# A change to a kernel

A Trainium2 kernel in Tile for eight cores. Each change is traced through the code before it is run; then its result is given, and at the end why.

## The inputs

From the reference program:

~~~python
D_MODEL = 1024
BATCH = 1
SEQ = 512
DEPTH = 1
GRID_W = 64
NA_HEADS = 8
NA_HEAD_DIM = 64
NA_WIN_H_MAX = 8
NA_WIN_W = 16
NA_WIDTH = NA_HEADS * NA_HEAD_DIM
MLA_HEADS = 8
MLA_Q_RANK = 384
MLA_KV_RANK = 256
MLA_NOPE_DIM = 64
MLA_ROPE_DIM = 32
MLA_V_DIM = 64
MLA_WIDTH = MLA_HEADS * MLA_V_DIM
ROPE_BASE = 10000.0
Q_BLOCK = 128
MIX_WIDTH = NA_WIDTH + MLA_WIDTH
IN_PROJ_WIDTH = 3 * NA_WIDTH + MLA_Q_RANK + MLA_KV_RANK + MLA_ROPE_DIM
PEER_HEADS = 8
PEER_N_KEYS = 128
PEER_N_EXPERTS = PEER_N_KEYS * PEER_N_KEYS
PEER_KEY_DIM = 256
PEER_TOPK = 16
PEER_CHUNK = 128
PLE_DIM = 256
DN_ALPHA = float((2 * DEPTH) ** 0.25)
DN_BETA = float((8 * DEPTH) ** -0.25)
LN_EPS = 1e-5
kernel_name = "hybrid_na_mla_peer_deepnorm_block"
_drawn_inputs = setup_float32
def setup_float32(seed: int = 0) -> dict:
    key = jax.random.key(0)
    ks = jax.random.split(key, 24)
    f32 = jnp.float32
    nrm = lambda k, shape, sc: jax.random.normal(k, shape, f32) * sc
    D = D_MODEL
    qd = MLA_NOPE_DIM + MLA_ROPE_DIM
    return {
        "x": nrm(ks[0], (BATCH, SEQ, D), 1.0),
        "p": nrm(ks[1], (DEPTH, BATCH, SEQ, PLE_DIM), 1.0),
        "emb_ln_g": 1.0 + nrm(ks[2], (D,), 0.02),
        "emb_ln_b": nrm(ks[3], (D,), 0.02),
        "w_in": nrm(ks[4], (DEPTH, D, IN_PROJ_WIDTH), D ** -0.5),
        "mla_q_norm_g": 1.0 + nrm(ks[5], (DEPTH, MLA_Q_RANK), 0.02),
        "mla_kv_norm_g": 1.0 + nrm(ks[6], (DEPTH, MLA_KV_RANK), 0.02),
        "w_uq": nrm(ks[7], (DEPTH, MLA_Q_RANK, MLA_HEADS * qd), MLA_Q_RANK ** -0.5),
        "w_ukv": nrm(ks[8], (DEPTH, MLA_KV_RANK, MLA_HEADS * (MLA_NOPE_DIM + MLA_V_DIM)), MLA_KV_RANK ** -0.5),
        "na_rpb": nrm(ks[9], (DEPTH, NA_HEADS, 2 * NA_WIN_H_MAX - 1, 2 * NA_WIN_W - 1), 0.5),
        "w_o": nrm(ks[10], (DEPTH, MIX_WIDTH, D), MIX_WIDTH ** -0.5 * DN_BETA),
        "ln1_g": 1.0 + nrm(ks[11], (DEPTH, D), 0.02),
        "ln1_b": nrm(ks[12], (DEPTH, D), 0.02),
        "peer_w_q": nrm(ks[13], (DEPTH, D, PEER_HEADS * PEER_KEY_DIM), D ** -0.5),
        "peer_sub_keys": nrm(ks[14], (DEPTH, 2, PEER_N_KEYS, PEER_KEY_DIM // 2), (PEER_KEY_DIM // 2) ** -0.5),
        "peer_u": nrm(ks[15], (DEPTH, PEER_N_EXPERTS, D), D ** -0.5),
        "peer_v": nrm(ks[16], (DEPTH, PEER_N_EXPERTS, D), DN_BETA * PEER_HEADS ** -0.5),
        "ple_w": nrm(ks[17], (DEPTH, PLE_DIM, D), PLE_DIM ** -0.5 * DN_BETA),
        "ple_gate_w": nrm(ks[18], (DEPTH, D, D), D ** -0.5),
        "ple_gate_b": nrm(ks[19], (DEPTH, D), 0.02),
        "ln2_g": 1.0 + nrm(ks[20], (DEPTH, D), 0.02),
        "ln2_b": nrm(ks[21], (DEPTH, D), 0.02),
    }
def setup_float32(seed=0):
    import zlib
    import numpy as np
    out = dict(_drawn_inputs(seed))
    spreads = {}
    factors = {'mla_q_norm_g': 8.0,
     'mla_kv_norm_g': 8.0,
     'ple_gate_b': 28.182,
     'ln2_g': 8.746,
     'ln2_b': 8.128,
     'na_rpb': 4.672}
    for name, (base, spread) in spreads.items():
        noise = np.random.default_rng([zlib.crc32(name.encode()), seed]).standard_normal(out[name].shape)
        drawn = base * np.exp(spread * noise) if base else spread * noise
        out[name] = __import__('jax').numpy.asarray(drawn.astype(out[name].dtype))
    for name, factor in factors.items():
        out[name] = (out[name] * factor).astype(out[name].dtype)
    return out
def setup_inputs():
    return {k: jnp.asarray(v).astype(jnp.bfloat16) for k, v in setup_float32(0).items()}
~~~

## The kernel

This version passes the check below.

~~~python
import ml_dtypes
import numpy as np
import concourse.bass as bass
import concourse.tile as tile
from concourse import mybir
from concourse.kernels.custom_comms.mesh import tile_mesh_allgather_device, tile_mesh_alltoall_device
BF = mybir.dt.bfloat16
HF = mybir.dt.float16
F32 = mybir.dt.float32
I32 = mybir.dt.int32
AF = mybir.ActivationFunctionType
ALU = mybir.AluOpType
AX = mybir.AxisListType
GROUPS = [list(range(8))]
ALL = ("core_a", "core_b", "hbm")
ALPHA = float(2 ** 0.25)
EPS = 1e-5
NEG = -1.0e30
AG = "R P F -> S P R F"
def input_shard_spec():
    return {
        "x": (None, ALL, None),
        "p": (None, None, ALL, None),
        "na_rpb": (None, ALL, None, None),
        "w_uq": (None, None, ALL),
        "w_ukv": (None, None, ALL),
        "peer_w_q": (None, None, ALL),
        "peer_u": (None, ALL, None),
        "peer_v": (None, ALL, None),
    }
def _rope_tables():
    t = np.arange(512)
    row = (t // 64).astype(np.float32)
    col = (t % 64).astype(np.float32)
    inv = (10000.0 ** (-np.arange(0, 16, 2, dtype=np.float32) / 16)).astype(np.float32)
    ang = np.concatenate([row[:, None] * inv[None], col[:, None] * inv[None]], axis=-1)
    return np.cos(ang).astype(np.float32), np.sin(ang).astype(np.float32)
def _consts():
    cos, sin = _rope_tables()
    cexp = np.repeat(cos, 2, axis=1)
    sexp = np.repeat(sin, 2, axis=1)
    sexp[:, 0::2] *= -1.0
    scale = 96.0 ** -0.5
    cs = np.concatenate([np.full((64, 512), scale, np.float32), cexp.T * scale, sexp.T * scale], axis=0)
    krt = np.concatenate([cexp, sexp], axis=1)
    z = np.zeros((31, 128), np.float32)
    for j in range(31):
        z[j, 78 - j] = 1.0
    q = np.arange(64)
    start = np.clip(q - 8, 0, 48)
    k = np.arange(64)
    ok = (k[None] >= start[:, None]) & (k[None] < start[:, None] + 16)
    mask = np.where(ok, 0.0, NEG).astype(np.float32)
    code = []
    for i in range(16):
        n = 16 if i == 0 else 8 if i == 1 else 5 if i < 4 else 3 if i < 8 else 1
        code += [i * 16 + j for j in range(n)]
    sel = np.zeros((8, 128, 64), np.float32)
    for c in range(8):
        sel[c, (c % 2) * 64 + np.arange(64), np.arange(64)] = 1.0
    return dict(
        sel=sel.reshape(1024, 64).astype(ml_dtypes.bfloat16),
        ident=np.eye(128, dtype=np.float32).astype(ml_dtypes.bfloat16),
        cs=np.ascontiguousarray(cs.astype(np.float32)),
        krt=np.ascontiguousarray(krt.astype(np.float32)),
        z=z.astype(ml_dtypes.bfloat16),
        mask=mask,
        code=np.broadcast_to(np.array(code, np.float32), (128, 54)).copy(),
    )
def kernel(tc, ins, outs):
    nc = tc.nc
    C = {k: nc.inline_tensor(v, name="cst_" + k) for k, v in _consts().items()}
    V, S, T, P, D = nc.vector, nc.scalar, nc.tensor, nc.gpsimd, nc.sync
    PS = bass.MemoryType.PSUM
    def allgather(out, in_):
        tile_mesh_allgather_device(tc, out, in_, AG, replica_groups=GROUPS)
    def alltoall(out, in_):
        tile_mesh_alltoall_device(tc, out, in_, replica_groups=GROUPS)
    PE, DVE, ACT, SP = (mybir.EngineType.PE, mybir.EngineType.DVE, mybir.EngineType.Activation, mybir.EngineType.SP)
    with tc.manual_schedule(engines={PE, DVE, ACT, SP}):
        _body(tc, nc, ins, outs, C, V, S, T, P, D, PS, allgather, alltoall)
def _body(tc, nc, ins, outs, C, V, S, T, P, D, PS, allgather, alltoall):
    pers = tc.alloc_tile_pool(name="pers", bufs=1)
    rA = tc.alloc_tile_pool(name="rA", bufs=1)
    rB = tc.alloc_tile_pool(name="rB", bufs=1)
    rU = tc.alloc_tile_pool(name="rU", bufs=1)
    rC = tc.alloc_tile_pool(name="rC", bufs=1)
    ps = tc.alloc_tile_pool(name="ps", bufs=2, space=PS)
    xo = pers.tile([64, 1024], BF, name="xo")
    D.dma_start(out=xo[:], in_=ins["x"][0, :, :])
    ident = pers.tile([128, 128], BF, name="ident")
    rpb = pers.tile([15, 31], BF, name="rpb")
    D.dma_start(out=rpb[:], in_=ins["na_rpb"][0, 0, :, :])
    zt = rC.tile([31, 128], BF, name="zt")
    D.dma_start(out=zt[:], in_=C["z"][:])
    mask = rC.tile([64, 64], F32, name="mask")
    prow = pers.tile([16, 128], BF, name="prow")
    prow2 = pers.tile([21, 128], BF, name="prow2")
    def load_rows(eng, dst, key, r0, n):
        src = ins[key]
        src = src[:] if len(src.shape) == 1 else src[0, :]
        eng.dma_start(out=dst[r0:r0 + n, :], in_=src.rearrange("(k p) -> k p", p=128))
    load_rows(S, prow, "emb_ln_g", 0, 8)
    S.dma_start(out=ident[:], in_=C["ident"][:])
    load_rows(S, prow, "emb_ln_b", 8, 8)
    mhalf = pers.tile([64, 1], F32, name="mhalf")
    V.memset(mhalf[:], -0.5)
    warm = pers.tile([64, 1], F32, name="warm")
    S.activation(warm[:], mhalf[:], AF.Square)
    for key, r0, n in (("ln1_g", 0, 8), ("ln1_b", 8, 8), ("mla_q_norm_g", 16, 3), ("mla_kv_norm_g", 19, 2)):
        load_rows(S, prow2, key, r0, n)
    wB = rC.tile([128, 8, 672], BF, name="wB")
    for g in range(2):
        D.dma_start(out=wB[:, 4 * g:4 * g + 4, :],
                    in_=ins["w_in"][0, 512 * g:512 * g + 512, 1536:2208].rearrange("(k p) c -> p k c", p=128))
    D.dma_start(out=mask[:], in_=C["mask"][:])
    pid = nc.sync.partition_id()
    wA = rC.tile([128, 8, 192], BF, name="wA")
    def load_wa(j):
        D.dma_start(out=wA[:, :, 64 * j:64 * j + 64],
                    in_=ins["w_in"][0].rearrange("(k p) c -> p k c", p=128)[:, :, bass.ds(pid * 64 + 512 * j, 64)])
    load_wa(0)
    load_wa(1)
    krt = pers.tile([64, 64], F32, name="krt")
    D.dma_start(out=krt[:], in_=C["krt"][bass.ds(pid * 64, 64), :])
    sel = pers.tile([128, 64], BF, name="sel")
    D.dma_start(out=sel[:], in_=C["sel"][bass.ds(pid * 128, 128), :])
    ones = pers.tile([1, 64], BF, name="ones")
    P.memset(ones[:], 1.0)
    kmask = pers.tile([128, 2], I32, name="kmask")
    P.memset(kmask[:, 0:1], -128)
    P.memset(kmask[:, 1:2], -256)
    kidx = pers.tile([128, 128], I32, name="kidx")
    P.iota(kidx[:], pattern=[[1, 128]], base=0, channel_multiplier=0)
    io16 = pers.tile([128, 16, 64], BF, name="io16")
    P.iota(io16[:], pattern=[[1, 16], [0, 64]], base=0, channel_multiplier=0, allow_small_or_imprecise_dtypes=True)
    io2 = pers.tile([128, 128, 2], BF, name="io2")
    P.iota(io2[:], pattern=[[1, 128], [0, 2]], base=0, channel_multiplier=0, allow_small_or_imprecise_dtypes=True)
    identh = pers.tile([128, 128], HF, name="identh")
    V.tensor_copy(identh[:], ident[:])
    def ln_stats(src, st, i):
        V.bn_stats(out=st[:, i, :], in_=src[:, 512 * i:512 * i + 512])
    def ln_apply(src, st, nm, dt):
        mv = pers.tile([64, 2], F32, name=nm + "mv")
        V.bn_aggr(out=mv[:], in_=st[:])
        rs = pers.tile([64, 1], F32, name=nm + "rs")
        V.tensor_scalar(out=rs[:], in0=mv[:, 1:2], scalar1=EPS, scalar2=None, op0=ALU.add)
        P.tensor_tensor(out=rs[:], in0=rs[:], in1=mhalf[:], op=ALU.pow)
        y = pers.tile([64, 1024], dt, name=nm + "y", tag="ly" if nm != "l1" else "l1y")
        V.tensor_scalar(out=y[:], in0=src[:], scalar1=mv[:, 0:1], scalar2=rs[:, 0:1], op0=ALU.subtract, op1=ALU.mult)
        return y
    def affine_rows(y, g, b, nm):
        o = pers.tile([64, 1024], F32, name=nm)
        P.tensor_tensor(out=o[:], in0=y[:], in1=g[:], op=ALU.mult)
        P.tensor_tensor(out=o[:], in0=o[:], in1=b[:], op=ALU.add)
        return o
    def transpose_rows(y, gcol, bcol, nm, dt):
        o = pers.tile([128, 8, 64], dt, name=nm)
        for h, (k0, k1) in enumerate(((0, 5), (5, 8))):
            pt = ps.tile([128, k1 - k0, 64], dt, name="tp")
            for k in range(k0, k1):
                T.transpose(pt[:, k - k0, :], y[:, 128 * k:128 * k + 128], (ident if dt == BF else identh)[0:64, 0:64])
            if h == 0:
                t1 = pers.tile([128, 5, 64], F32, name="t1")
                V.tensor_tensor(out=t1[:], in0=pt[:], in1=gT[:, gcol:gcol + 5].unsqueeze(2).to_broadcast([128, 5, 64]), op=ALU.mult)
                V.tensor_tensor(out=o[:, 0:5, :], in0=t1[:], in1=gT[:, bcol:bcol + 5].unsqueeze(2).to_broadcast([128, 5, 64]), op=ALU.add)
            else:
                for k in range(k0, k1):
                    S.activation(o[:, k, :], pt[:, k - k0, :], AF.Identity, scale=gT[:, gcol + k:gcol + k + 1],
                                 bias=gT[:, bcol + k:bcol + k + 1])
        return o
    est = pers.tile([64, 2, 6], F32, name="est")
    rps = ps.tile([31, 15], BF, name="tp")
    T.transpose(rps[:], rpb[:], ident[0:15, 0:15])
    rpbT = rC.tile([31, 15], BF, name="rpbT")
    ln_stats(xo, est, 0)
    V.tensor_copy(rpbT[:], rps[:])
    ln_stats(xo, est, 1)
    gT = pers.tile([128, 37], F32, name="gT")
    tbp = []
    def tbmm(hb):
        tps = ps.tile([64, 32, 16], F32, name="ut")
        tbp.append(tps)
        for kc in range(32 * hb, 32 * hb + 32):
            T.matmul(tps[:, kc - 32 * hb, 0:15], lhsT=zt[:, 63 - kc:127 - kc], rhs=rpbT[:], start=True, stop=True)
    tbmm(0)
    gps = ps.tile([128, 16], BF, name="tp")
    T.transpose(gps[:], prow[:], ident[0:16, 0:16])
    S.copy(gT[:, 0:16], gps[:])
    y0 = ln_apply(xo, est, "e", HF)
    hTo = transpose_rows(y0, 0, 8, "hTo", HF)
    tbmm(1)
    hTa = rC.tile([128, 8, 8, 64], HF, name="hTa")
    allgather(hTa[:].rearrange("p r k t -> p r (k t)"), hTo[:].rearrange("p k t -> p (k t)"))
    zk = ps.tile([64, 288], F32, name="mm")
    zq = ps.tile([64, 384], F32, name="mm")
    for k in range(8):
        T.matmul(zk[:], lhsT=hTo[:, k, :], rhs=wB[:, k, 384:672], start=(k == 0), stop=(k == 7))
    for k in range(8):
        T.matmul(zq[:], lhsT=hTo[:, k, :], rhs=wB[:, k, 0:384], start=(k == 0), stop=(k == 7))
    wuqb = rC.tile([128, 3, 96], BF, name="wuqb")
    wukvb = rC.tile([128, 2, 128], BF, name="wukvb")
    wuq = rC.tile([128, 3, 128], HF, name="wuq")
    wukv = rC.tile([128, 2, 128], HF, name="wukv")
    cs = rC.tile([128, 512], F32, name="cs")
    wo = rC.tile([128, 8, 1024], BF, name="wo")
    def load_wo(hp, q):
        D.dma_start(out=wo[64 * hp:64 * hp + 64, 4 * q:4 * q + 4, :],
                    in_=ins["w_o"][0, 512 * hp + 256 * q:512 * hp + 256 * q + 256, :].rearrange("(r p) d -> p r d", p=64))
    V.memset(wA[0:1, 0, 128:129], 0.0)
    TB = rC.tile([128, 1024], BF, name="TB")
    for hb in range(2):
        V.tensor_tensor(
            out=TB[0:64, 0:960].rearrange("p (d k) -> p d k", k=64)[:, :, 32 * hb:32 * hb + 32],
            in0=tbp[hb][:, :, 0:15].rearrange("p k d -> p d k"),
            in1=mask[:, 32 * hb:32 * hb + 32].unsqueeze(1).to_broadcast([64, 15, 32]), op=ALU.add)
    load_wa(2)
    D.dma_start(out=wuqb[:], in_=ins["w_uq"][0].rearrange("(k p) c -> p k c", p=128))
    D.dma_start(out=wukvb[:], in_=ins["w_ukv"][0].rearrange("(k p) c -> p k c", p=128))
    D.dma_start(out=cs[:], in_=C["cs"][:])
    crow = rC.tile([64, 768], HF, name="crow")
    P.memset(crow[:, 640:704], 0.0)
    sq = rC.tile([64, 384], F32, name="sq")
    ss = pers.tile([64, 2], F32, name="ss")
    S.activation(sq[:, 0:256], zk[:, 0:256], AF.Square, accum_out=ss[:, 1:2])
    S.activation(sq[:], zq[:], AF.Square, accum_out=ss[:, 0:1])
    rr = pers.tile([64, 2], F32, name="rr")
    krc = rC.tile([64, 32], F32, name="krc")
    krs = rC.tile([64, 32], F32, name="krs")
    kr2 = zk[:, 256:288].rearrange("p (i two) -> p i two", two=2)
    ks2 = krs[:].rearrange("p (i two) -> p i two", two=2)
    sn2 = krt[:, 32:64].rearrange("p (i two) -> p i two", two=2)
    V.tensor_tensor(out=krc[:], in0=zk[:, 256:288], in1=krt[:, 0:32], op=ALU.mult)
    V.tensor_tensor(out=ks2[:, :, 0], in0=kr2[:, :, 1], in1=sn2[:, :, 0], op=ALU.mult)
    V.tensor_tensor(out=ks2[:, :, 1], in0=kr2[:, :, 0], in1=sn2[:, :, 1], op=ALU.mult)
    V.tensor_scalar(out=rr[:, 1:2], in0=ss[:, 1:2], scalar1=1.0 / 256, scalar2=EPS, op0=ALU.mult, op1=ALU.add)
    V.tensor_tensor(out=crow[:, 704:768].rearrange("p (a c) -> p a c", a=2), in0=krc[:].unsqueeze(1).to_broadcast([64, 2, 32]),
                    in1=krs[:].unsqueeze(1).to_broadcast([64, 2, 32]), op=ALU.add)
    V.tensor_scalar(out=rr[:, 0:1], in0=ss[:, 0:1], scalar1=1.0 / 384, scalar2=EPS, op0=ALU.mult, op1=ALU.add)
    P.tensor_tensor(out=rr[:], in0=rr[:], in1=mhalf[:].to_broadcast([64, 2]), op=ALU.pow)
    V.tensor_scalar(out=crow[:, 384:640], in0=zk[:, 0:256], scalar1=rr[:, 1:2], scalar2=None, op0=ALU.mult)
    S.mul(crow[:, 0:384], zq[:], rr[:, 0:1])
    qk = ps.tile([128, 512], F32, name="sc")
    for k in range(8):
        T.matmul(qk[:], lhsT=wA[:, k, 0:128], rhs=hTa[:, :, k, :], start=(k == 0), stop=(k == 7))
    ctp = ps.tile([128, 6, 64], HF, name="tp")
    for k in (3, 4, 5, 0, 1, 2):
        T.transpose(ctp[:, k, :], crow[:, 128 * k:128 * k + 128], identh[0:64, 0:64])
    cTo = rC.tile([128, 6, 64], HF, name="cTo")
    V.tensor_copy(cTo[:], ctp[:])
    QT = [rC.tile([64, 512], HF, name="QTn"), rC.tile([128, 512], HF, name="QTm")]
    KT = [rC.tile([64, 512], HF, name="KTn"), rC.tile([128, 512], HF, name="KTm")]
    vT = rC.tile([128, 512], BF, name="vT")
    Vr = rC.tile([128, 2, 4, 64], BF, name="Vr")
    S.mul(QT[0][:], qk[0:64, :], 0.125)
    V.tensor_copy(KT[0][:], qk[64:128, :])
    cTa = rC.tile([128, 8, 6, 64], HF, name="cTa")
    allgather(cTa[:].rearrange("p r k t -> p r (k t)"), cTo[:].rearrange("p k t -> p (k t)"))
    gps2 = ps.tile([128, 21], BF, name="tp")
    T.transpose(gps2[:], prow2[:], ident[0:21, 0:21])
    S.copy(gT[:, 16:37], gps2[:])
    S.copy(TB[64:128, 64:1024], TB[0:64, 0:960])
    for k in range(3):
        V.tensor_scalar(out=wuq[:, k, 0:96], in0=wuqb[:, k, :], scalar1=gT[:, 32 + k:33 + k], scalar2=None, op0=ALU.mult)
    for k in range(2):
        V.tensor_scalar(out=wukv[:, k, :], in0=wukvb[:, k, :], scalar1=gT[:, 35 + k:36 + k], scalar2=None, op0=ALU.mult)
    sw = wuq[:, :, 96:128].rearrange("p k (i two) -> p k i two", two=2)
    so = wuq[:, :, 64:96].rearrange("p k (i two) -> p k i two", two=2)
    V.tensor_copy(sw[:, :, :, 0], so[:, :, :, 1])
    V.tensor_copy(sw[:, :, :, 1], so[:, :, :, 0])
    V.memset(wo[0:1, 0, 0:1], 0.0)
    load_wo(0, 0)
    load_wo(0, 1)
    load_wo(1, 0)
    load_wo(1, 1)
    bc = {}
    def load_bc(key):
        bc[key] = pers.tile([64, 1024], BF, name="bc_" + key, tag="bc_" + key.replace("emb_ln", "ln2"))
        src = ins[key]
        src = src[:].unsqueeze(0) if len(src.shape) == 1 else src[0:1, :]
        D.dma_start(out=bc[key][:], in_=src.to_broadcast([64, 1024]))
    load_bc("emb_ln_g")
    load_bc("emb_ln_b")
    uT = rB.tile([128, 8, 2048], BF, name="uT", offset=0)
    uview = ins["peer_u"][0].rearrange("(e p) d -> p e d", p=128)
    un = []
    def load_u(g):
        ut = rA.tile([128, 2, 1024], BF, name="un%d" % g, offset=4096 * g)
        D.dma_start(out=ut[:], in_=uview[:, 2 * g:2 * g + 2, :])
        un.append(ut)
    skr = pers.tile([128, 2, 128], BF, name="skr")
    D.dma_start(out=skr[:], in_=ins["peer_sub_keys"][0].rearrange("a k d -> k a d"))
    po = pers.tile([64, 256], BF, name="po")
    D.dma_start(out=po[:], in_=ins["p"][0, 0, :, :])
    gb = pers.tile([1, 1024], BF, name="gb")
    D.dma_start(out=gb[:], in_=ins["ple_gate_b"][0:1, :])
    codef = pers.tile([128, 54], F32, name="codef")
    D.dma_start(out=codef[:], in_=C["code"][:])
    wq = pers.tile([128, 8, 256], BF, name="wq")
    D.dma_start(out=wq[:], in_=ins["peer_w_q"][0].rearrange("(k p) c -> p k c", p=128))
    for g in range(3):
        load_u(g)
    sums = rC.tile([128, 2, 4], F32, name="sums")
    negm = rC.tile([128, 2, 4], F32, name="negm")
    arow = rC.tile([128, 4, 128], BF, name="arow")
    ov = {}
    prt = {}
    ptt = {}
    def score(n):
        hd, i = divmod(n, 4)
        sp = ps.tile([128, 512], F32, name="sc")
        T.matmul(sp[:], lhsT=QT[hd][:, 128 * i:128 * i + 128], rhs=KT[hd][:], start=True, stop=(hd == 1))
        if hd == 0:
            T.matmul(sp[:], lhsT=ident[:], rhs=TB[:, 64 * (7 - 2 * i):64 * (7 - 2 * i) + 512], start=False, stop=True)
        V.tensor_reduce(out=negm[:, hd, i:i + 1], in_=sp[:], axis=AX.X, op=ALU.max, negate=True)
        prt[n] = rC.tile([128, 512], BF, name="pr", bufs=3)
        S.activation(prt[n][:], sp[:], AF.Exp, bias=negm[:, hd, i:i + 1], accum_out=sums[:, hd, i:i + 1])
    def trans(n):
        tp = ps.tile([128, 4, 128], BF, name="tp")
        for kt in range(4):
            T.transpose(tp[:, kt, :], prt[n][:, 128 * kt:128 * kt + 128], ident[:])
        ptt[n] = rC.tile([128, 4, 128], BF, name="PT", bufs=3)
        if n in (1, 4, 6):
            S.copy(ptt[n][:], tp[:])
        else:
            V.tensor_copy(ptt[n][:], tp[:])
    def vrows(hd):
        vp = ps.tile([128, 4, 64], BF, name="tp")
        for kt in range(4):
            T.transpose(vp[:, kt, :], vT[64 * hd:64 * hd + 64, 128 * kt:128 * kt + 128], ident[64 * hd:64 * hd + 64, 64 * hd:64 * hd + 64])
        S.copy(Vr[:, hd, :, :], vp[:])
    def pv(n):
        hd, i = divmod(n, 4)
        if i == 0:
            ov[hd] = ps.tile([128, 4, 64], F32, name="mm")
        for kt in range(4):
            T.matmul(ov[hd][:, i, :], lhsT=ptt[n][:, kt, :], rhs=Vr[:, hd, kt, :], start=(kt == 0), stop=(kt == 3))
        if i == 3:
            V.reciprocal(sums[:, hd, :], sums[:, hd, :])
            V.tensor_tensor(out=arow[:, :, 64 * hd:64 * hd + 64], in0=ov[hd][:],
                            in1=sums[:, hd, :].unsqueeze(2).to_broadcast([128, 4, 64]), op=ALU.mult)
    def mla_proj():
        qm = ps.tile([128, 512], F32, name="mm")
        for k in range(3):
            T.matmul(qm[:], lhsT=wuq[:, k, :], rhs=cTa[:, :, k, :], start=(k == 0), stop=(k == 2))
        km = ps.tile([128, 512], F32, name="ut")
        for k in range(2):
            T.matmul(km[:], lhsT=wukv[:, k, :], rhs=cTa[:, :, 3 + k, :], start=(k == 0), stop=(k == 1))
        V.tensor_copy(KT[1][64:128, :].rearrange("p (r t) -> p r t", r=8), cTa[64:128, :, 5, :])
        V.tensor_tensor(out=QT[1][:], in0=qm[:], in1=cs[:], op=ALU.mult)
        S.copy(KT[1][0:64, :], km[0:64, :])
        S.copy(vT[64:128, :], km[64:128, :])
    vn = ps.tile([64, 512], F32, name="mm")
    for k in range(8):
        T.matmul(vn[:], lhsT=wA[:, k, 128:192], rhs=hTa[:, :, k, :], start=(k == 0), stop=(k == 7))
    S.copy(vT[0:64, :], vn[:])
    score(0)
    score(1)
    vrows(0)
    for n in range(8):
        if n + 2 < 8:
            score(n + 2)
        if n == 1:
            mla_proj()
        trans(n)
        if n == 3:
            vrows(1)
        if n >= 1:
            pv(n - 1)
    pv(7)
    ap = ps.tile([128, 4, 128], BF, name="tp")
    for i in range(4):
        T.transpose(ap[:, i, :], arow[:, i, :], ident[:])
    aT = rC.tile([128, 512], BF, name="aT")
    V.tensor_copy(aT[:].rearrange("p (i t) -> p i t", i=4), ap[:])
    aR = rC.tile([128, 8, 64], BF, name="aR")
    alltoall(aR[:], aT[:].rearrange("p (s t) -> p s t", s=8))
    def utrans(e, eng):
        up = ps.tile([128, 8, 128], BF, name="ut")
        for k in range(8):
            T.transpose(up[:, k, :], un[e // 2][:, e % 2, 128 * k:128 * k + 128], ident[:])
        if eng == 0:
            V.tensor_copy(uT[:, :, 128 * e:128 * e + 128], up[:])
        else:
            S.copy(uT[:, :, 128 * e:128 * e + 128], up[:])
    skp = ps.tile([128, 2, 128], BF, name="tp")
    for a in range(2):
        T.transpose(skp[:, a, :], skr[:, a, :], ident[:])
    skT = pers.tile([128, 2, 128], BF, name="skT")
    S.copy(skT[:], skp[:])
    utrans(0, 0)
    plw = pers.tile([128, 2, 1024], BF, name="plw")
    V.memset(plw[0:1, 0, 0:1], 0.0)
    D.dma_start(out=plw[:], in_=ins["ple_w"][0].rearrange("(k p) c -> p k c", p=128))
    gw = rU.tile([128, 8, 1024], BF, name="gw", offset=0)
    for g in range(4):
        D.dma_start(out=gw[:, 2 * g:2 * g + 2, :],
                    in_=ins["ple_gate_w"][0, 256 * g:256 * g + 256, :].rearrange("(k p) c -> p k c", p=128))
    ppp = ps.tile([128, 2, 64], BF, name="tp")
    for a in range(2):
        T.transpose(ppp[:, a, :], po[:, 128 * a:128 * a + 128], ident[0:64, 0:64])
    pT = pers.tile([128, 2, 64], BF, name="pT")
    V.tensor_scalar(out=pT[:], in0=ppp[:], scalar1=0.5, scalar2=None, op0=ALU.mult)
    for e in range(1, 3):
        utrans(e, e % 2)
    h0 = affine_rows(y0, bc["emb_ln_g"], bc["emb_ln_b"], "hrow")
    r1 = pers.tile([64, 1024], F32, name="r1")
    lst = pers.tile([64, 2, 6], F32, name="lst")
    for n in range(2):
        mx = ps.tile([64, 512], F32, name="mm")
        for r in range(8):
            T.matmul(mx[:], lhsT=aR[:, r, :], rhs=wo[:, r, 512 * n:512 * n + 512], start=(r == 0), stop=(r == 7))
        V.scalar_tensor_tensor(out=r1[:, 512 * n:512 * n + 512], in0=h0[:, 512 * n:512 * n + 512], scalar=ALPHA,
                               in1=mx[:], op0=ALU.mult, op1=ALU.add)
        ln_stats(r1, lst, n)
    for e in range(3, 6):
        utrans(e, 1)
    y1 = ln_apply(r1, lst, "l1", BF)
    h1To = transpose_rows(y1, 16, 24, "h1To", BF)
    h1Ta = pers.tile([128, 8, 8, 64], BF, name="h1Ta")
    allgather(h1Ta[:].rearrange("p r k t -> p r (k t)"), h1To[:].rearrange("p k t -> p (k t)"))
    codei = pers.tile([128, 54], I32, name="codei")
    V.tensor_copy(codei[:], codef[:])
    gp = ps.tile([128, 8, 64], F32, name="tp")
    pp = ps.tile([128, 8, 64], F32, name="tp")
    def gate(d):
        for k in range(8):
            T.matmul(gp[:, d, :], lhsT=gw[:, k, 128 * d:128 * d + 128], rhs=h1To[:, k, :], start=(k == 0), stop=False)
        T.matmul(gp[:, d, :], lhsT=gb[:, 128 * d:128 * d + 128], rhs=ones[:], start=False, stop=True)
        for k in range(2):
            T.matmul(pp[:, d, :], lhsT=plw[:, k, 128 * d:128 * d + 128], rhs=pT[:, k, :], start=(k == 0), stop=(k == 1))
    un3 = rA.tile([128, 2, 1024], BF, name="un3", offset=4096 * 3)
    V.memset(un3[0:1, 0, 0:1], 0.0)
    D.dma_start(out=un3[:], in_=uview[:, 6:8, :])
    un.append(un3)
    for g in range(4, 8):
        load_u(g)
    for d in range(5):
        gate(d)
    qT = pers.tile([128, 2, 512], BF, name="qT")
    Sm = pers.tile([128, 4, 2, 128], F32, name="Sm")
    for a in range(2):
        qp = ps.tile([128, 512], F32, name="mm")
        for k in range(8):
            T.matmul(qp[:], lhsT=wq[:, k, 128 * a:128 * a + 128], rhs=h1Ta[:, :, k, :], start=(k == 0), stop=(k == 7))
        S.copy(qT[:, a, :], qp[:])
        gate(5 + a)
    gate(7)
    th = pers.tile([128, 8, 64], F32, name="th", tag="r1")
    r2 = pers.tile([128, 8, 64], F32, name="r2")
    S.activation(th[:], gp[:], AF.Tanh, scale=0.5)
    for b in range(2):
        sp = ps.tile([128, 2, 2, 128], F32, name="mm")
        for i in range(2):
            for a in range(2):
                T.matmul(sp[:, i, a, :], lhsT=qT[:, a, 256 * b + 128 * i:256 * b + 128 * i + 128], rhs=skT[:, a, :], start=True, stop=True)
        V.scalar_tensor_tensor(out=Sm[:, 2 * b:2 * b + 2].rearrange("p s a k -> p (s a) k").bitcast(I32),
                               in0=sp[:].rearrange("p s a k -> p (s a) k").bitcast(I32), scalar=kmask[:, 0:1],
                               in1=kidx[:].unsqueeze(1).to_broadcast([128, 4, 128]), op0=ALU.bitwise_and, op1=ALU.bitwise_or)
    rC.release()
    rD = tc.alloc_tile_pool(name="rD", bufs=1)
    vts = []
    for g in range(8):
        vg = rA.tile([128, 2, 1024], BF, name="vt%d" % g, offset=4096 * g)
        if g == 0:
            V.memset(vg[0:1, 0, 0:1], 0.0)
        D.dma_start(out=vg[:], in_=ins["peer_v"][0].rearrange("(e p) d -> p e d", p=128)[:, 2 * g:2 * g + 2, :])
        vts.append(vg)
    for key in ("ln2_g", "ln2_b"):
        load_bc(key)
    def vw(e, d):
        return vts[e // 2][:, e % 2, 128 * d:128 * d + 128]
    Hs = rD.tile([128, 16, 512], BF, name="Hs")
    def ustream():
        for e in range(16):
            hp = ps.tile([128, 512], F32, name=("sc", "mm")[e % 2])
            if 1 <= e < 11:
                utrans(5 + e, 1)
            for k in range(8):
                T.matmul(hp[:], lhsT=uT[:, k, 128 * e:128 * e + 128], rhs=h1Ta[:, :, k, :], start=(k == 0), stop=(k == 7))
                if k == 7:
                    S.activation(Hs[:, e, :], hp[:], AF.Gelu)
                yield
    us = ustream()
    def umm(n):
        for _ in range(n):
            next(us, None)
    umm(32)
    V1 = rD.tile([128, 4, 2, 16], F32, name="V1")
    for s in range(4):
        for a in range(2):
            V.max(out=V1[:, s, a, 0:8], in_=Sm[:, s, a, :])
        for a in range(2):
            V.match_replace(out=Sm[:, s, a, :], in_to_replace=V1[:, s, a, 0:8], in_values=Sm[:, s, a, :], imm_value=NEG)
        for a in range(2):
            V.max(out=V1[:, s, a, 8:16], in_=Sm[:, s, a, :])
    cand = rD.tile([128, 4, 54], F32, name="cand")
    off = 0
    for i0, ni, nj in ((0, 1, 16), (1, 1, 8), (2, 2, 5), (4, 4, 3), (8, 8, 1)):
        V.tensor_tensor(out=cand[:, :, off:off + ni * nj].rearrange("p s (i j) -> p s i j", j=nj),
                        in0=V1[:, :, 0, i0:i0 + ni].unsqueeze(3).to_broadcast([128, 4, ni, nj]),
                        in1=V1[:, :, 1, 0:nj].unsqueeze(2).to_broadcast([128, 4, ni, nj]), op=ALU.add)
        off += ni * nj
    V.scalar_tensor_tensor(out=cand[:].bitcast(I32), in0=cand[:].bitcast(I32), scalar=kmask[:, 1:2],
                           in1=codei[:].unsqueeze(1).to_broadcast([128, 4, 54]), op0=ALU.bitwise_and, op1=ALU.bitwise_or)
    CV = rD.tile([128, 4, 16], F32, name="CV")
    for s in range(4):
        V.max(out=CV[:, s, 0:8], in_=cand[:, s, :])
    for s in range(4):
        V.match_replace(out=cand[:, s, :], in_to_replace=CV[:, s, 0:8], in_values=cand[:, s, :], imm_value=NEG)
    for s in range(4):
        V.max(out=CV[:, s, 8:16], in_=cand[:, s, :])
    EG = rD.tile([128, 4, 2, 3, 16], BF, name="EG")
    ex = rD.tile([128, 4, 16], F32, name="ex")
    V.tensor_tensor(out=ex[:], in0=CV[:], in1=CV[:, :, 0:1].to_broadcast([128, 4, 16]), op=ALU.subtract)
    S.activation(ex[:], ex[:], AF.Exp)
    umm(18)
    V.scalar_tensor_tensor(out=th[:], in0=th[:], scalar=1.0, in1=pp[:], op0=ALU.add, op1=ALU.mult)
    V.scalar_tensor_tensor(out=r2[:], in0=h1To[:], scalar=ALPHA, in1=th[:], op0=ALU.mult, op1=ALU.add)
    ki = rD.tile([128, 128], I32, name="ki")
    V.tensor_scalar(out=ki[:], in0=V1[:].rearrange("p s a i -> p (s a i)").bitcast(I32), scalar1=127, scalar2=None, op0=ALU.bitwise_and)
    kb = rD.tile([128, 4, 2, 16], BF, name="kb")
    V.tensor_copy(kb[:].rearrange("p s a i -> p (s a i)"), ki[:])
    ab = rD.tile([128, 2, 64], I32, name="ab")
    cvi = CV[:].rearrange("p s k -> p (s k)").bitcast(I32)
    V.tensor_scalar(out=ab[:, 0, :], in0=cvi, scalar1=4, scalar2=15, op0=ALU.logical_shift_right, op1=ALU.bitwise_and)
    V.tensor_scalar(out=ab[:, 1, :], in0=cvi, scalar1=15, scalar2=None, op0=ALU.bitwise_and)
    abb = rD.tile([128, 2, 64], BF, name="abb")
    V.tensor_copy(abb[:], ab[:])
    es = rD.tile([128, 4], F32, name="es")
    for a in range(2):
        oh = rD.tile([128, 16, 64], BF, name="oh")
        V.tensor_tensor(out=oh[:], in0=abb[:, a, :].unsqueeze(1).to_broadcast([128, 16, 64]), in1=io16[:], op=ALU.is_equal)
        V.tensor_tensor(out=oh[:].rearrange("p i (s k) -> p s i k", s=4), in0=oh[:].rearrange("p i (s k) -> p s i k", s=4),
                        in1=kb[:, :, a, :].unsqueeze(3).to_broadcast([128, 4, 16, 16]), op=ALU.mult)
        for w in (8, 4, 2):
            V.tensor_tensor(out=oh[:, 0:w, :], in0=oh[:, 0:w, :], in1=oh[:, w:2 * w, :], op=ALU.add)
        V.tensor_tensor(out=EG[:, :, :, a, :], in0=oh[:, 0, :].rearrange("p (s k) -> p s k", s=4).unsqueeze(2).to_broadcast([128, 4, 2, 16]),
                        in1=oh[:, 1, :].rearrange("p (s k) -> p s k", s=4).unsqueeze(2).to_broadcast([128, 4, 2, 16]), op=ALU.add)
        if a == 0:
            V.tensor_reduce(out=es[:], in_=ex[:], axis=AX.X, op=ALU.add)
            V.reciprocal(es[:], es[:])
            for u in range(2):
                V.tensor_tensor(out=EG[:, :, u, 2, :], in0=ex[:], in1=es[:].unsqueeze(2).to_broadcast([128, 4, 16]), op=ALU.mult)
    er = rD.tile([128, 8, 48], BF, name="er")
    alltoall(er[:], EG[:].rearrange("p s u a r -> p (s u) (a r)"))
    erc = rD.tile([128, 3, 8, 16], BF, name="erc")
    V.tensor_copy(erc[:], er[:].rearrange("p h (a r) -> p a h r", a=3))
    umm(14)
    ep = ps.tile([128, 3, 64], F32, name="tp")
    for a in range(3):
        T.matmul(ep[:, a, :], lhsT=erc[:, a, :, :].rearrange("p h r -> p (h r)"), rhs=sel[:], start=True, stop=True)
    eT = rD.tile([128, 3, 64], BF, name="eT")
    V.tensor_copy(eT[:], ep[:])
    TA = 40
    TB2 = 64 - TA
    gsp = [rD.tile([128, 128, TA], BF, name="gsa"), rD.tile([128, 128, TB2], BF, name="gsb")]
    grp = [rU.tile([128, 8, 16, TA], BF, name="gra", offset=0), rU.tile([128, 8, 16, TB2], BF, name="grb", offset=256 * TA)]
    def gsend(h):
        alltoall(grp[h][:].rearrange("p r e t -> p r (e t)"), gsp[h][:].rearrange("p (s e) t -> p s (e t)", s=8))
    for ch in range(8):
        E1 = rD.tile([128, 4, 128, 2], BF, name="E1", bufs=3)
        E2 = rD.tile([128, 4, 128, 2], BF, name="E2", bufs=3)
        def tok(a):
            return eT[:, a, 8 * ch:8 * ch + 8].rearrange("p (c t) -> p c t", t=2).unsqueeze(2).to_broadcast([128, 4, 128, 2])
        iob = io2[:].unsqueeze(1).to_broadcast([128, 4, 128, 2])
        V.tensor_tensor(out=E2[:], in0=iob, in1=tok(1), op=ALU.is_equal)
        V.tensor_tensor(out=E1[:], in0=iob, in1=tok(0), op=ALU.is_equal)
        (P if ch in (2, 5) else V).tensor_tensor(out=E2[:], in0=E2[:], in1=tok(2), op=ALU.mult)
        umm(5)
        for b in range(2):
            gp = ps.tile([128, 4, 128], F32, name="ut")
            for t in range(4):
                tt = 4 * b + t
                T.matmul(gp[:, t, :], lhsT=E2[:, tt // 2, :, tt % 2], rhs=E1[:, tt // 2, :, tt % 2], start=True, stop=True)
            h, t0 = (0, 8 * ch + 4 * b) if ch < TA // 8 else (1, 8 * ch + 4 * b - TA)
            S.copy(gsp[h][:, :, t0:t0 + 4].rearrange("p e t -> p t e"), gp[:])
        if ch in (TA // 8 - 1, 7):
            gsend(ch // 7)
    umm(200)
    for h, (t0, n) in enumerate(((0, TA), (TA, TB2))):
        for e in range(16):
            hv = Hs[:, e, :].rearrange("p (r t) -> p r t", r=8)[:, :, t0:t0 + n]
            V.tensor_tensor(out=hv, in0=hv, in1=grp[h][:, :, e, :], op=ALU.mult)
    def hs(e, t0, n):
        return Hs[:, e, :].rearrange("p (r t) -> p r t", r=8)[:, :, t0:t0 + n]
    def exch(nm, n, off):
        a = rB.tile([128, 8, 4, n], BF, name="ys" + nm, offset=off)
        b = rB.tile([128, 8, 4, n], BF, name="yv" + nm, offset=off + 64 * n)
        return a, b
    def send(y):
        alltoall(y[1][:].rearrange("p r d t -> p r (d t)"), y[0][:].rearrange("p r d t -> p r (d t)"))
    ya = [exch("a0", TA, 0), exch("a1", TA, 128 * TA)]
    yb = [exch("b0", TB2, 256 * TA), exch("b1", TB2, 256 * TA + 128 * TB2)]
    yp = [ps.tile([128, 8, TA], F32, name=nm) for nm in ("sc", "sc", "ut", "ut")]
    for e in range(16):
        for d in range(4):
            T.matmul(yp[d][:], lhsT=vw(e, d), rhs=hs(e, 0, TA), start=(e == 0), stop=(e == 15))
    for d in range(4):
        (V.tensor_copy if d % 2 == 0 else S.copy)(ya[0][0][:, :, d, :], yp[d][:])
    send(ya[0])
    for d in range(4):
        yq = ps.tile([128, 8, TA], F32, name="mm")
        for e in range(16):
            T.matmul(yq[:], lhsT=vw(e, 4 + d), rhs=hs(e, 0, TA), start=(e == 0), stop=(e == 15))
        (V.tensor_copy if d % 2 == 0 else S.copy)(ya[1][0][:, :, d, :], yq[:])
    send(ya[1])
    def part_b(h, between=None):
        for d in range(4):
            if d % 2 == 0:
                yq = ps.tile([128, 2, 8, TB2], F32, name="sc")
            for e in range(16):
                T.matmul(yq[:, d % 2, :, :], lhsT=vw(e, 4 * h + d), rhs=hs(e, TA, TB2), start=(e == 0), stop=(e == 15))
            if d == 1 and between is not None:
                between()
            if d % 2 == 1:
                S.copy(yb[h][0][:, :, d - 1:d + 1, :], yq[:].rearrange("p d r t -> p r d t"))
    def sums4(y, h, t0, n):
        red = rD.tile([128, 28 * n], HF, name="red", tag="gsa")
        def part(w, o):
            return red[:, o * 4 * n:(o + w) * 4 * n].rearrange("p (r d t) -> p r d t", r=w, d=4)
        t4, t2, t1 = part(4, 0), part(2, 4), part(1, 6)
        V.tensor_tensor(out=t4, in0=y[:, 0:4], in1=y[:, 4:8], op=ALU.add)
        V.tensor_tensor(out=t2, in0=t4[:, 0:2], in1=t4[:, 2:4], op=ALU.add)
        V.tensor_tensor(out=t1, in0=t2[:, 0:1], in1=t2[:, 1:2], op=ALU.add)
        t = rD.tile([128, 4, n], HF, name="ts%d" % n, bufs=2)
        V.tensor_tensor(out=t[:], in0=t1[:, 0], in1=r2[:, 4 * h:4 * h + 4, t0:t0 + n], op=ALU.add)
        return t
    def rows(t, n, tag):
        fp = ps.tile([n, 4, 128], F32, name=tag)
        for d in range(4):
            T.matmul(fp[:, d, :], lhsT=t[:, d, :], rhs=identh[:], start=True, stop=True)
        return fp
    def ln2_stat(fp, st, h):
        V.bn_stats(out=st[:, h, :], in_=fp[:].rearrange("p d c -> p (d c)"))
    def ln2(fps, st, n, nm):
        mv = pers.tile([n, 2], F32, name="mv" + nm)
        V.bn_aggr(out=mv[:], in_=st[:])
        rs = pers.tile([n, 1], F32, name="rs" + nm)
        V.tensor_scalar(out=rs[:], in0=mv[:, 1:2], scalar1=EPS, scalar2=None, op0=ALU.add)
        P.tensor_tensor(out=rs[:], in0=rs[:], in1=mhalf[0:n, :], op=ALU.pow)
        c = rB.tile([n, 1024], F32, name="c" + nm, offset=(20480 if nm == "a" else 24576))
        y = pers.tile([n, 1024], BF, name="y" + nm, tag="ly" if nm == "a" else "l1y")
        for h in range(2):
            V.scalar_tensor_tensor(out=c[:, 512 * h:512 * h + 512], in0=fps[h][:].rearrange("p d c -> p (d c)"), scalar=mv[:, 0:1],
                                   in1=bc["ln2_g"][0:n, 512 * h:512 * h + 512], op0=ALU.subtract, op1=ALU.mult)
        V.scalar_tensor_tensor(out=y[:], in0=c[:], scalar=rs[:, 0:1], in1=bc["ln2_b"][0:n, :], op0=ALU.mult, op1=ALU.add)
        return y
    orow = outs[0][0].rearrange("(r t) d -> t r d", r=8)
    sta = pers.tile([TA, 2, 6], F32, name="sta")
    stb = pers.tile([TB2, 2, 6], F32, name="stb")
    ta0 = sums4(ya[0][1], 0, 0, TA)
    fa = []
    def first_rows():
        fa.append(rows(ta0, TA, "tp"))
        ln2_stat(fa[0], sta, 0)
    part_b(0, first_rows)
    send(yb[0])
    ta1 = sums4(ya[1][1], 1, 0, TA)
    fa.append(rows(ta1, TA, "tp"))
    ln2_stat(fa[1], sta, 1)
    part_b(1)
    oy = ln2(fa, sta, TA, "a")
    fina = rU.tile([TA, 8, 1024], BF, name="fina", offset=0)
    allgather(fina[:], oy[:])
    D.dma_start(out=orow[0:TA], in_=fina[:])
    send(yb[1])
    tb0 = sums4(yb[0][1], 0, TA, TB2)
    fb = [rows(tb0, TB2, "ut")]
    ln2_stat(fb[0], stb, 0)
    tb1 = sums4(yb[1][1], 1, TA, TB2)
    fb.append(rows(tb1, TB2, "ut"))
    ln2_stat(fb[1], stb, 1)
    oz = ln2(fb, stb, TB2, "b")
    finb = rD.tile([TB2, 8, 1024], BF, name="finb", tag="Hs")
    allgather(finb[:], oz[:])
    D.dma_start(out=orow[TA:64], in_=finb[:])
    ps.release()
    rD.release()
    rU.release()
    rB.release()
    rA.release()
    pers.release()
~~~

## The check

Each version is built for the chip and then run in the instruction-level simulator with its race detector on. The run must end, and the outputs must be finite and agree with the reference within bounds. A version can fail by a data race, a semaphore race, a deadlock, NaN or inf, wrong values, a read of memory that it has not written, or a refusal by the build. The simulator fills memory that was never written with NaN and refuses most reads of bytes that still belong to an earlier tile. Tile gives a tile its slot at its first write; tiles of one tag take their slots in the order in which the code first writes them, while other ready work may be reordered; a deadlock over slots is found when the kernel is built. The race detector takes semaphore waits and drains, with what follows from them, as order. Queue order serves between TensorE's matmuls and transposes, except in the row-tile case below; on another engine it does not order a compute instruction's write after an earlier compute instruction's read, whatever the distance. It also counts as data races, when nothing orders them, two engines on one PSUM bank and 32-partition quadrant, reads included; two matmuls from different row tiles of one tiling mode into one bank and quadrant; and two Pool instructions in which different Q7 cores both read or both write the same 16 partitions, the cores being counted from each operand's start partition. A wait on an engine's compute instruction covers its earlier compute instructions. Most reads of SBUF or PSUM bytes last written under another tensor's name are refused, padding included.

## Change 1, to the kernel above

~~~diff
--- before.py
+++ after.py
@@ -466,8 +466,14 @@
             V.memset(vg[0:1, 0, 0:1], 0.0)
         D.dma_start(out=vg[:], in_=ins["peer_v"][0].rearrange("(e p) d -> p e d", p=128)[:, 2 * g:2 * g + 2, :])
         vts.append(vg)
+    bs = []
     for key in ("ln2_g", "ln2_b"):
         load_bc(key)
+        bt = rD.tile([56, 512], BF, name="bs_" + key)
+        P.memset(bt[:], 0.0)
+        for h in range(2):
+            D.dma_start(out=bt[32 * h:32 * h + 24, :], in_=ins[key][0:1, 512 * h:512 * h + 512].to_broadcast([24, 512]))
+        bs.append(bt)
     def vw(e, d):
         return vts[e // 2][:, e % 2, 128 * d:128 * d + 128]
     Hs = rD.tile([128, 16, 512], BF, name="Hs")
@@ -584,14 +590,14 @@
             V.tensor_tensor(out=hv, in0=hv, in1=grp[h][:, :, e, :], op=ALU.mult)
     def hs(e, t0, n):
         return Hs[:, e, :].rearrange("p (r t) -> p r t", r=8)[:, :, t0:t0 + n]
-    def exch(nm, n, off):
-        a = rB.tile([128, 8, 4, n], BF, name="ys" + nm, offset=off)
-        b = rB.tile([128, 8, 4, n], BF, name="yv" + nm, offset=off + 64 * n)
+    def exch(nm, nd, n, off):
+        a = rB.tile([128, 8, nd, n], BF, name="ys" + nm, offset=off)
+        b = rB.tile([128, 8, nd, n], BF, name="yv" + nm, offset=off + 16 * nd * n)
         return a, b
     def send(y):
         alltoall(y[1][:].rearrange("p r d t -> p r (d t)"), y[0][:].rearrange("p r d t -> p r (d t)"))
-    ya = [exch("a0", TA, 0), exch("a1", TA, 128 * TA)]
-    yb = [exch("b0", TB2, 256 * TA), exch("b1", TB2, 256 * TA + 128 * TB2)]
+    ya = [exch("a0", 4, TA, 0), exch("a1", 4, TA, 128 * TA)]
+    yb = [exch("b0", 6, TB2, 256 * TA), exch("b1", 2, TB2, 256 * TA + 192 * TB2)]
     yp = [ps.tile([128, 8, TA], F32, name=nm) for nm in ("sc", "sc", "ut", "ut")]
     for e in range(16):
         for d in range(4):
@@ -605,26 +611,25 @@
             T.matmul(yq[:], lhsT=vw(e, 4 + d), rhs=hs(e, 0, TA), start=(e == 0), stop=(e == 15))
         (V.tensor_copy if d % 2 == 0 else S.copy)(ya[1][0][:, :, d, :], yq[:])
     send(ya[1])
-    def part_b(h, between=None):
-        for d in range(4):
-            if d % 2 == 0:
-                yq = ps.tile([128, 2, 8, TB2], F32, name="sc")
+    def part_b(d0):
+        yq = ps.tile([128, 2, 8, TB2], F32, name="sc")
+        for d in range(2):
             for e in range(16):
-                T.matmul(yq[:, d % 2, :, :], lhsT=vw(e, 4 * h + d), rhs=hs(e, TA, TB2), start=(e == 0), stop=(e == 15))
-            if d == 1 and between is not None:
-                between()
-            if d % 2 == 1:
-                S.copy(yb[h][0][:, :, d - 1:d + 1, :], yq[:].rearrange("p d r t -> p r d t"))
-    def sums4(y, h, t0, n):
-        red = rD.tile([128, 28 * n], HF, name="red", tag="gsa")
+                T.matmul(yq[:, d, :, :], lhsT=vw(e, d0 + d), rhs=hs(e, TA, TB2), start=(e == 0), stop=(e == 15))
+        dst = yb[1][0][:] if d0 == 6 else yb[0][0][:, :, d0:d0 + 2, :]
+        S.copy(dst, yq[:].rearrange("p d r t -> p r d t"))
+    def sums(y, d0, nd, t0, n, t):
+        red = rD.tile([128, 7 * nd * n], HF, name="red", tag="gsa")
         def part(w, o):
-            return red[:, o * 4 * n:(o + w) * 4 * n].rearrange("p (r d t) -> p r d t", r=w, d=4)
+            return red[:, o * nd * n:(o + w) * nd * n].rearrange("p (r d t) -> p r d t", r=w, d=nd)
         t4, t2, t1 = part(4, 0), part(2, 4), part(1, 6)
         V.tensor_tensor(out=t4, in0=y[:, 0:4], in1=y[:, 4:8], op=ALU.add)
         V.tensor_tensor(out=t2, in0=t4[:, 0:2], in1=t4[:, 2:4], op=ALU.add)
         V.tensor_tensor(out=t1, in0=t2[:, 0:1], in1=t2[:, 1:2], op=ALU.add)
+        V.tensor_tensor(out=t, in0=t1[:, 0], in1=r2[:, d0:d0 + nd, t0:t0 + n], op=ALU.add)
+    def sums4(y, h, t0, n):
         t = rD.tile([128, 4, n], HF, name="ts%d" % n, bufs=2)
-        V.tensor_tensor(out=t[:], in0=t1[:, 0], in1=r2[:, 4 * h:4 * h + 4, t0:t0 + n], op=ALU.add)
+        sums(y, 4 * h, 4, t0, n, t[:])
         return t
     def rows(t, n, tag):
         fp = ps.tile([n, 4, 128], F32, name=tag)
@@ -648,33 +653,57 @@
         return y
     orow = outs[0][0].rearrange("(r t) d -> t r d", r=8)
     sta = pers.tile([TA, 2, 6], F32, name="sta")
-    stb = pers.tile([TB2, 2, 6], F32, name="stb")
+    tsb0 = rD.tile([128, 6, 32], HF, name="tsb0")
+    tsb1 = rD.tile([128, 2, TB2], HF, name="tsb1")
+    P.memset(tsb0[:], 0.0)
+    stb = pers.tile([56, 3, 6], F32, name="stb")
+    P.memset(stb[:], 0.0)
     ta0 = sums4(ya[0][1], 0, 0, TA)
-    fa = []
-    def first_rows():
-        fa.append(rows(ta0, TA, "tp"))
-        ln2_stat(fa[0], sta, 0)
-    part_b(0, first_rows)
-    send(yb[0])
+    part_b(0)
+    fa = [rows(ta0, TA, "tp")]
+    ln2_stat(fa[0], sta, 0)
+    part_b(2)
     ta1 = sums4(ya[1][1], 1, 0, TA)
     fa.append(rows(ta1, TA, "tp"))
     ln2_stat(fa[1], sta, 1)
-    part_b(1)
+    part_b(4)
+    send(yb[0])
     oy = ln2(fa, sta, TA, "a")
+    part_b(6)
     fina = rU.tile([TA, 8, 1024], BF, name="fina", offset=0)
     allgather(fina[:], oy[:])
     D.dma_start(out=orow[0:TA], in_=fina[:])
     send(yb[1])
-    tb0 = sums4(yb[0][1], 0, TA, TB2)
-    fb = [rows(tb0, TB2, "ut")]
-    ln2_stat(fb[0], stb, 0)
-    tb1 = sums4(yb[1][1], 1, TA, TB2)
-    fb.append(rows(tb1, TB2, "ut"))
-    ln2_stat(fb[1], stb, 1)
-    oz = ln2(fb, stb, TB2, "b")
-    finb = rD.tile([TB2, 8, 1024], BF, name="finb", tag="Hs")
+    fb = ps.tile([56, 4, 128], F32, name="ut")
+    sums(yb[0][1], 0, 6, TA, TB2, tsb0[:, :, 0:TB2])
+    for d in range(4):
+        T.matmul(fb[0:32, d, :], lhsT=tsb0[:, d, :], rhs=identh[:], start=True, stop=True)
+    for d in range(2):
+        T.matmul(fb[32:32 + TB2, d, :], lhsT=tsb0[:, 4 + d, 0:TB2], rhs=identh[:], start=True, stop=True)
+    B0, B1 = slice(0, TB2), slice(32, 32 + TB2)
+    V.bn_stats(out=stb[B0, 0, :], in_=fb[B0].rearrange("p d c -> p (d c)"))
+    V.bn_stats(out=stb[B1, 1, :], in_=fb[B1, 0:2].rearrange("p d c -> p (d c)"))
+    V.tensor_copy(stb[B1, 0, :], stb[B0, 0, :])
+    V.tensor_copy(stb[B0, 1, :], stb[B1, 1, :])
+    sums(yb[1][1], 6, 2, TA, TB2, tsb1[:])
+    for d in range(2):
+        T.matmul(fb[32:32 + TB2, 2 + d, :], lhsT=tsb1[:, d, :], rhs=identh[:], start=True, stop=True)
+    V.bn_stats(out=stb[B1, 2, :], in_=fb[B1, 2:4].rearrange("p d c -> p (d c)"))
+    V.tensor_copy(stb[B0, 2, :], stb[B1, 2, :])
+    mvb = pers.tile([56, 2], F32, name="mvb")
+    V.bn_aggr(out=mvb[:], in_=stb[:])
+    rsb = pers.tile([56, 1], F32, name="rsb")
+    V.tensor_scalar(out=rsb[:], in0=mvb[:, 1:2], scalar1=EPS, scalar2=None, op0=ALU.add)
+    P.tensor_tensor(out=rsb[:], in0=rsb[:], in1=mhalf[0:56, :], op=ALU.pow)
+    cb = rB.tile([56, 512], F32, name="cb", offset=24576)
+    oz = pers.tile([56, 512], BF, name="oz", tag="l1y")
+    V.scalar_tensor_tensor(out=cb[:], in0=fb[:].rearrange("p d c -> p (d c)"), scalar=mvb[:, 0:1], in1=bs[0][:],
+                           op0=ALU.subtract, op1=ALU.mult)
+    V.scalar_tensor_tensor(out=oz[:], in0=cb[:], scalar=rsb[:, 0:1], in1=bs[1][:], op0=ALU.mult, op1=ALU.add)
+    finb = rD.tile([56, 8, 512], BF, name="finb", tag="Hs")
     allgather(finb[:], oz[:])
-    D.dma_start(out=orow[TA:64], in_=finb[:])
+    D.dma_start(out=orow[TA:64, :, 0:512], in_=finb[B0])
+    S.dma_start(out=orow[TA:64, :, 512:1024], in_=finb[B1])
     ps.release()
     rD.release()
     rU.release()
~~~

### Trace

1. Hunks in order.
   - After the peer_v loads, two rD tiles `bs_ln2_g` and `bs_ln2_b` [56,512] BF are added, each memset on Pool and then filled by two DMAs on SP.
   - `exch` takes `nd`. `yb` becomes 6 blocks plus 2 blocks in rB.
   - `part_b(d0)` does one pair of blocks per call in tag "sc". `sums` takes `nd` and an output.
   - The tail gains `tsb0`, `tsb1` and `stb` [56,3,6]. One PSUM tile `fb` [56,4,128] in "ut" replaces two. `cb`, `oz` and `finb` span 56 partitions, with two output DMAs (SP, ACT).

2. Python names. `def sums` rebinds the local that held the rC tile `sums`, which `score` and `pv` capture. Neither is called after `pv(7)`, which comes before the rebinding, and `sums4` runs only after it. The rebinding is harmless.

3. rB bytes. `ya` fills 0..10240.
   - `ysb0` is 8*6*24*2 = 2304 bytes at 10240, and `off + 16 * nd * n` puts `yvb0` at 12544, ending at 14848.
   - `yb[1]` starts at 10240 + 192*24 = 14848. Its halves are 768 bytes each, ending at 16384.
   - `ca` takes 20480..24576, and `cb` takes 24576..26624. Nothing overlaps among these.

4. Does `send(yb[0])` cover all six blocks? `part_b(0)`, `part_b(2)` and `part_b(4)` copy blocks 0:2, 2:4 and 4:6 before it. `part_b(6)` writes the whole two-block `yb[1][0]`. Each `yq` is 2*8*24*4 = 1536 bytes, one bank. The `start=True` of d=1 clears bits only after d=0's sixteen matmuls are complete, and bits are not data, so block 0 keeps its sums.

5. Space, since the rC phase is near the limit.
   - pers, rounded to 32 bytes, comes to 56096 with `stb` at 96 instead of 64. rA 32768, rB 32768 and rU 16384 bring it to 138016.
   - rC sums to 71072 (`wo` 16384, `wB` 10752, `hTa` 8192, `cTa` 6144 and the rest). The total is 209088 against about 208 KiB usable, per the Trainium skill's SBUF page, so about 3,700 bytes remain after the extra 32.
   - rD was near 54 KB and gains about 2.1 KB, still below rC. It fits.

6. `bs` tiles. `P.memset(bt[:], 0.0)` writes all 56 rows first, then the DMAs fill rows 0:24 and 32:56, which Tile orders by overlap. The later readers `bs[0][:]` and `bs[1][:]` see rows 24:32 as zeros. The memset takes over bytes at the head of the old rC, and all users of rC come before it in the code, so SP does not wait on anything behind itself.

7. `sums` shapes. For `nd=6`, `red` is 7*6*24 = 1008 HF elements, 2016 bytes in the `gsa` slot of 10240. Parts start at 0, 4 and 6 times 144, the last ending at 1008. The output `tsb0[:, :, 0:24]` matches `r2[:, 0:6, 40:64]`. For `nd=2`, 336 elements and `r2[:, 6:8, 40:64]` match `tsb1`. `P.memset(tsb0[:], 0.0)` supplies columns 24:32, which the four 32-column matmuls read.

8. PSUM `fb`: 4*128*4 = 2048 bytes, one bank.
   - Rows 0:32 get columns d=0..3 from blocks 0..3. Rows 32:56 get blocks 4,5 in d=0,1 and 6,7 in d=2,3. The `cb` instruction therefore reads only written cells, rows 24:32 holding zeros.
   - Output starts 0 and 32 are legal column tiles, and K=128 throughout gives no second row tile.
   - Does the late `fb[32:56, 2 + d, :]` damage d=0,1? The skill's PSUM page says `first_mm` clears bits, not data, over the bank and written quadrants. Nothing accumulates there later, so blocks 4 and 5 stand.
   - V's `bn_stats` reads against PE's late writes share a bank within one tensor, and Tile serializes that pair.

9. Which statistics reach which rows? Rows B0: slot 0 own (512 features), slot 1 from `stb[B1, 1, :]`, slot 2 from `stb[B1, 2, :]`. Rows B1: slot 0 from B0, slots 1 and 2 own (256 each). All three slots cover the 1024 features. The groups are of unequal size, so the aggregate must weight by count. The 6-wide record for two streams fits a count, mean and scaled variance each; the skill does not state the layout. The copies each have one input, starting at quadrant edges.

10. Rows 24:32 of `stb`. Writers: `P.memset(stb[:], 0.0)`, then every `bn_stats` and copy uses `B0 = slice(0, 24)` or `B1 = slice(32, 56)`. So eight rows keep all eighteen values at 0, counts included. `V.bn_aggr(out=mvb[:], in_=stb[:])` runs over all 56 rows. A count-weighted mean there is 0 / 0. The unequal groups of step 9 need that weighting, so the same reading that makes the live rows right gives the padding rows NaN, unless the instruction guards an empty total; the skill does not say.

11. Where would that NaN go? `rsb` rows 24:32 take NaN + EPS and then `pow`. `cb` computes (0 - NaN) * 0 = NaN, and the zero weights in `bs` do not remove it. `oz` carries it, and `allgather(finb[:], oz[:])` ships all 56 rows. The output DMAs take only `finb[B0]` and `finb[B1]`, so the output stays finite. The failure would be NaN on the way, in values that instructions read. No line masks these rows.

12. Output and slots. `orow[TA:64, :, 0:512]` is [24,8,512], equal to `finb[B0]`; B1 takes the other half. `finb` is 8192 bytes in the `Hs` slot, first written after `part_b(6)`'s matmuls, the last readers of `Hs`. `oz` is 1024 bytes in `l1y`, after y1's readers.

13. Queue cycles. PE runs `part_b(0)`, rows of ta0, `part_b(2)`, rows of ta1, `part_b(4)`, then `part_b(6)`. DVE's `ta0` waits on `send(ya[0])`, sent before. The "sc" slots free through copies (ACT's, and DVE's for `yp[0]`) that depend on PE alone. `send(yb[1])` follows `part_b(6)` and precedes `tsb1`'s use. No cycle appears.

14. Weighing: layout, space, bank order and queues hold. The one exposed place is the zero counts in rows 24:32 feeding `bn_aggr`, certain on every schedule if the empty total divides. The forecast is NaN on the way, with a pass nearly as likely if an empty count is guarded or the unused rows are tolerated.

Verdict before the run: it produces NaN or inf (chance of passing: 47 in 100).

### Result

The version produced NaN or inf.

~~~text
concourse.bass_interp.WorkerFailure: Worker process crashed during simulation: 1 (exit code 1), 2 (exit code 1), 3 (exit code 1), 4 (exit code 1), 5 (exit code 1), 6 (exit code 1), 8 (exit code 1)
Worker 1 raised bass_rust.NonfiniteError: mvb_1811 has 8 nan elements, 14.285714285714285%
(The other workers' errors are in this exception's `raised`, and on stderr.)
~~~

## Trying a fix

Step 10 found it: `mvb` is the output of `bn_aggr`, and its 8 NaN elements match rows 24:32 of `stb`, whose counts are zero. 8 of 56 is 14.28%, likely the one-column read `mvb[:, 1:2]`. Those rows need nonzero counts; filling `stb` with 1.0 supplies them.

~~~diff
--- before.py
+++ after.py
@@ -658,5 +658,5 @@
     P.memset(tsb0[:], 0.0)
     stb = pers.tile([56, 3, 6], F32, name="stb")
-    P.memset(stb[:], 0.0)
+    P.memset(stb[:], 1.0)
     ta0 = sums4(ya[0][1], 0, 0, TA)
     part_b(0)
~~~

Rows 24:32 then hold counts, means and spreads of 1, so the aggregate should be finite with a variance that is not negative, and `pow` stays finite. `cb` becomes (0 - 1) * 0. Live rows overwrite all eighteen values, so their results do not move, and no space or order changes. The remaining risk is hidden behind the crash: the weighting of unequal groups, or the gather over 56 rows. Chance of passing: 86 in 100.

The patched version passed the check.

The run confirms that the check accepts a fill of 1.0; the patched version was not run on a chip. It cures the fault for the check: the eight padding rows now hold counts, and the aggregate over them is finite. It adds no wait and gives up no overlap and no part of the change. The forecast's hidden risks, the weighting of unequal groups and the gather over 56 rows, did not show.

## Why change 1 failed

The rule that decides the case comes from the message: a non-finite value in a tile that an instruction reads can stop the run, even where no result takes it. Before the change `stb` had `TB2` rows and two slots, and both calls of `ln2_stat` wrote every row, so no zero count could reach `bn_aggr`. After the change, too, the padding rows stay apart from the result: the output DMAs read only `finb[B0]` and `finb[B1]`, and no later instruction mixes partitions.

On a chip. Only the checker objects to this; by the code and the pages no harm to the result on a chip follows (not run).

The trace in hindsight. The forecast was right. Step 10 decided it, and the result settles its open doubt, whether an empty total is guarded: in the simulator it is not. Step 9's count weighting rested on a record layout inferred from its width; the pass of the patched version is consistent with it. Step 11 says "`rsb` rows 24:32 take NaN + EPS", which supposes NaN in the variance column; that is likely, though the message does not name the column. The failing run stopped at `mvb`, so the rest of that step was not reached. Step 5's rC total recounts as 71072, but its pers total, given without terms, recounts to 56160 bytes, 64 more than it says, so 64 bytes fewer remain than it counts; its conclusion that the version fits stands.

To carry over. When a tile is padded to place two row groups at partitions 0 and 32, follow the gap rows through every full-tile instruction: a zero fill that is safe for sums leaves `bn_aggr` with zero counts.
